# A change to a kernel

A Trainium2 kernel in Tile. Each change is traced through the code before it is run; then its result is given, and at the end why.

## The inputs

From the reference program:

~~~python
D_MODEL = 1024
BATCH = 1
SEQ = 256
DEPTH = 2
HEAD_DIM = 64
NSA_HEADS = 8
NSA_KV_HEADS = 2
NSA_GROUP = NSA_HEADS // NSA_KV_HEADS
RET_HEADS = 8
CMP_BLOCK = 32
CMP_STRIDE = 16
CMP_HIDDEN = 256
SEL_BLOCK = 64
N_SELECT = 16
N_LOCAL_SEL = 2
WINDOW = 512
Q_BLOCK = 128
RET_CHUNK = 128
D_FF = 3584
N_EXPERTS = 8
TOP_K = 2
PLE_DIM = 256
EPS = 1e-6
NEG_INF = -1e30
BIG = 1e9
N_DENSE = (DEPTH + 1) // 2
N_MOE = DEPTH // 2
NSA_Q_COLS = NSA_HEADS * HEAD_DIM
NSA_KV_COLS = NSA_KV_HEADS * HEAD_DIM
NSA_GATE_COLS = 3 * NSA_HEADS
RET_COLS = RET_HEADS * HEAD_DIM
SPLIT_SIZES = (NSA_Q_COLS,) + (NSA_KV_COLS,) * 6 + (NSA_GATE_COLS,) + (RET_COLS,) * 4
IN_COLS = NSA_Q_COLS + 6 * NSA_KV_COLS + NSA_GATE_COLS + 4 * RET_COLS
MIX_WIDTH = NSA_Q_COLS + RET_COLS
kernel_name = "hybrid_nsa_retention_moe_ple"
_drawn_inputs = setup_inputs
def setup_inputs(seed: int = 0) -> dict:
    key = jax.random.key(seed)
    k = jax.random.split(key, 21)
    nrm = lambda kk, shape, scale: jax.random.normal(kk, shape, jnp.float32) * scale
    gain = lambda kk, shape: 1.0 + 0.01 * jax.random.normal(kk, shape, jnp.float32)
    return {
        "x": nrm(k[0], (BATCH, SEQ, D_MODEL), 1.0),
        "p": nrm(k[1], (DEPTH, BATCH, SEQ, PLE_DIM), 1.0),
        "w_in": nrm(k[2], (DEPTH, D_MODEL, IN_COLS), D_MODEL ** -0.5),
        "w_out": nrm(k[3], (DEPTH, MIX_WIDTH, D_MODEL), MIX_WIDTH ** -0.5),
        "g_mix": gain(k[4], (DEPTH, D_MODEL)),
        "g_ffn": gain(k[5], (DEPTH, D_MODEL)),
        "g_ple": gain(k[6], (DEPTH, D_MODEL)),
        "g_final": gain(k[7], (D_MODEL,)),
        "cmp_pos": nrm(k[8], (DEPTH, 2, CMP_BLOCK, HEAD_DIM), 0.1),
        "cmp_w1": nrm(k[9], (DEPTH, 2, CMP_BLOCK, HEAD_DIM, CMP_HIDDEN), (CMP_BLOCK * HEAD_DIM) ** -0.5),
        "cmp_w2": nrm(k[10], (DEPTH, 2, CMP_HIDDEN, HEAD_DIM), CMP_HIDDEN ** -0.5),
        "ret_gn": gain(k[11], (DEPTH, RET_COLS)),
        "ffn_gate": nrm(k[12], (N_DENSE, D_MODEL, D_FF), D_MODEL ** -0.5),
        "ffn_up": nrm(k[13], (N_DENSE, D_MODEL, D_FF), D_MODEL ** -0.5),
        "ffn_down": nrm(k[14], (N_DENSE, D_FF, D_MODEL), D_FF ** -0.5),
        "moe_router": nrm(k[15], (N_MOE, D_MODEL, N_EXPERTS), D_MODEL ** -0.5),
        "moe_gate": nrm(k[16], (N_MOE, N_EXPERTS, D_MODEL, D_FF), D_MODEL ** -0.5),
        "moe_up": nrm(k[17], (N_MOE, N_EXPERTS, D_MODEL, D_FF), D_MODEL ** -0.5),
        "moe_down": nrm(k[18], (N_MOE, N_EXPERTS, D_FF, D_MODEL), D_FF ** -0.5),
        "ple_proj": nrm(k[19], (DEPTH, PLE_DIM, D_MODEL), PLE_DIM ** -0.5),
        "ple_gate": nrm(k[20], (DEPTH, D_MODEL, D_MODEL), D_MODEL ** -0.5),
    }
def setup_inputs(seed=0):
    import zlib
    import numpy as np
    out = dict(_drawn_inputs(seed))
    spreads = {}
    factors = {'g_ple': 200.0, 'g_final': 188.901, 'ret_gn': 10.033, 'g_ffn': 5.103, 'cmp_pos': 3.239}
    for name, (base, spread) in spreads.items():
        noise = np.random.default_rng([zlib.crc32(name.encode()), seed]).standard_normal(out[name].shape)
        drawn = base * np.exp(spread * noise) if base else spread * noise
        out[name] = __import__('jax').numpy.asarray(drawn.astype(out[name].dtype))
    for name, factor in factors.items():
        out[name] = (out[name] * factor).astype(out[name].dtype)
    return out
~~~

## The kernel

This version passes the check below. Parts that the changes do not touch are left out, as marked.

~~~python
from contextlib import ExitStack
import numpy as np
import concourse.bass as bass
import concourse.tile as tile
from concourse import mybir
from concourse._compat import with_exitstack
F32 = mybir.dt.float32
F32R = mybir.dt.float32r
I32 = mybir.dt.int32
AF = mybir.ActivationFunctionType
ALU = mybir.AluOpType
AX = mybir.AxisListType
S, D, FF, NE, PLE = 256, 1024, 3584, 8, 256
DEPTH = 2
KC = D // 128
NT = S // 128
FCH = FF // 512
CAP = 128
# ... lines 19 to 23 left out
def shape_constants():
    c = {}
    c["ident"] = np.eye(128, dtype=np.float32)
    p = np.arange(128)[:, None]
    k = np.arange(256)[None, :]
    dist = (128 + p - k).astype(np.float64)
    c["dist"] = np.where(dist >= 0, dist, BIG).astype(np.float32)
# ... lines 31 to 36 left out
    c["qscale"] = qs.reshape(128, 4)
    c["slopes"] = sl.reshape(128, 16)
# ... lines 39 to 49 left out
    c["cdist"] = np.where(ok, dc, BIG).astype(np.float32).reshape(128, 32)
    c["cmask"] = ok.astype(np.float32).reshape(128, 32)
    comb = np.zeros((4, 2, 16, 2, 16), np.float32)
    for g in range(2):
        for i in range(15):
            comb[:, g, i, g, i] = 1.0
    comb[:, 0, 15, :, :15] = 1.0
    c["comb"] = comb.reshape(128, 32)
    vm = np.zeros((4, 2, 16, 4, 2), np.float32)
    for a in range(4):
        for g in range(2):
            vm[a, g, :, a, g] = 1.0
    c["vmask"] = vm.reshape(128, 8)
    c["tri"] = (np.arange(128)[:, None] < np.arange(128)[None, :]).astype(np.float32)
# ... lines 64 to 70 stand in the diff
    for n in names:
        at[n] = (o, o + small[n].shape[1])
        o = at[n][1]
    return c, at
@with_exitstack
def trunk(ctx: ExitStack, tc: tile.TileContext, a, cst, at, out, stop=None):
    nc = tc.nc
    ctx.enter_context(nc.allow_non_contiguous_dma(reason="strided parameter loads")) if hasattr(
        nc, "allow_non_contiguous_dma") else None
    base = ctx.enter_context(tc.tile_pool(name="base", bufs=1))
    rawp = ctx.enter_context(tc.tile_pool(name="rawp", bufs=RAWS))
    hip = ctx.enter_context(tc.tile_pool(name="hip", bufs=PARTS))
    lop = ctx.enter_context(tc.tile_pool(name="lop", bufs=PARTS))
    nrm = ctx.enter_context(tc.tile_pool(name="nrm", bufs=1))
    small = ctx.enter_context(tc.tile_pool(name="small", bufs=2))
    psw = ctx.enter_context(tc.tile_pool(name="psw", bufs=4, space=bass.MemoryType.PSUM))
    psa = ctx.enter_context(tc.tile_pool(name="psa", bufs=4, space=bass.MemoryType.PSUM))
    def bank(n=512):
        w = psw.tile([128, 512], F32, name="w")
        return w
    def acc():
        w = psa.tile([128, 512], F32, name="acc")
        return w
# ... lines 94 to 99 stand in the diff
    one = small.tile([128, 128], F32, name="diag")
    nc.vector.memset(one, 1.0)
    nc.vector.tensor_copy(tri[:, 1], one)
    ones = tri[:, 1].bitcast(F32)
    rt = base.tile([128, KC, NE], F32, name="rt")
    def residual_in(N):
        nc.sync.dma_start(h[:, 0], a["x"][0, 0:128, :])
        nc.scalar.dma_start(ident, cst["pack"][:, 0:128])
        N.gains()
        for n in range(2):
            N.half(0, n)
    def rest_in(N):
        nc.sync.dma_start(h[:, 1], a["x"][0, 128:256, :])
        for n in range(2):
            N.half(1, n)
        nc.sync.dma_start(pack[:, 128:], cst["pack"][:, 128:])
        rows = nrm.tile([128, 128], F32, name="junk")
        nc.vector.memset(rows, 0.0)
        nc.scalar.dma_start(rows[0:8], a["ret_gn"].rearrange("i (c p) -> (i c) p", p=128))
        nc.scalar.dma_start(rows[8:72], a["cmp_pos"].rearrange("i k (j a) d -> (i k j) (a d)", a=2))
        return rows
    def transpose_rows(rows):
        pg = bank()
        nc.tensor.transpose(pg[:, 0:128], rows, ident)
        nc.scalar.copy(gT, pg[:, 0:128])
        nc.scalar.copy(tri[:, 0], K["tri"])
    marks = {}
    def load(src, shape):
        n = shape[0] * shape[1]
        raw = rawp.tile([128, 2048], F32, name="raw")
        v = raw[:, :n].rearrange("p (a b) -> p a b", b=shape[1])
        nc.sync.dma_start(v, src)
        return raw, v
    def order(i, before):
        if before is not None:
            tc.add_manual_dep(i.ins, before.ins.name,
# ... lines 136 to 157 stand in the diff
        order(nc.tensor.matmul(o, l[0], r[0], start=start, stop=False, skip_group_check=skip), behind)
        nc.tensor.matmul(o, l[0], r[1], start=False, stop=False, skip_group_check=skip)
        nc.tensor.matmul(o, l[1], r[0], start=False, stop=stop, skip_group_check=skip)
    def pair(x, *ix):
        return x[0].__getitem__(ix), x[1].__getitem__(ix)
    def rsqrt(v, n):
# ... lines 164 to 175 left out
    class Norm:
        def __init__(self, src):
            self.src = src
            self.g = nrm.tile([128, D], F32, name="gb")
            self.x = None
            self.ss = small.tile([128, NT, 2], F32, name="ss")
        def gains(self):
            nc.sync.dma_start(self.g, bass.AP(tensor=self.src.tensor, offset=self.src.offset, ap=[[0, 128], [1, D]]))
            return self
        def half(self, t, n):
            if self.x is None:
                self.x = nrm.tile([128, NT, D], F32, name="xn")
            ns = slice(n * 512, (n + 1) * 512)
            marks["x"] = nc.vector.tensor_tensor(self.x[:, t, ns], h[:, t, ns], self.g[:, ns], op=ALU.mult)
            junk = nrm.tile([128, 512], F32, name="junk")
            nc.scalar.activation(junk, h[:, t, ns], AF.Square, scale=1.0 / 32.0, accum_out=self.ss[:, t, n:n + 1])
        def begin(self):
            self.hi = nrm.tile([128, KC, S], F32R, name="xhi")
            self.lo = nrm.tile([128, KC, S], F32R, name="xlo")
            return self.hi, self.lo
        def tile(self, t):
            q = slice(t * 128, (t + 1) * 128)
            for b in range(KC // 4):
                p = bank()
                for j in range(4):
                    k = 4 * b + j
                    nc.tensor.transpose(p[:, j * 128:(j + 1) * 128], self.x[:, t, k * 128:(k + 1) * 128], ident)
                pv = p.rearrange("p (k s) -> p k s", k=4)
                ks = slice(4 * b, 4 * b + 4)
                nc.scalar.copy(self.hi[:, ks, q], pv)
                nc.vector.tensor_tensor(self.lo[:, ks, q], pv, self.hi[:, ks, q].bitcast(F32), op=ALU.subtract)
        def factors(self, t, times=()):
# ... lines 208 to 219 left out
            for j, c in enumerate((1.0,) + tuple(times)):
                nc.vector.tensor_scalar(r[:, j:j + 1], y, c * -3.0 / 256.0, None, op0=ALU.mult)
            return [r[:, j:j + 1] for j in range(1 + len(times))]
    def along(rs):
        p = bank()
        for t in range(NT):
            d = small.tile([128, 128], F32, name="diag")
            nc.vector.tensor_scalar(d, ident, rs[t], None, op0=ALU.mult)
            nc.tensor.matmul(p[:, t * 128:(t + 1) * 128], ones, d, start=True, stop=True)
        R = nrm.tile([128, S], F32, name="R")
        nc.vector.tensor_copy(R, p[:, 0:S])
        return R
    def to_pair(pool, src, shape, name, bufs=None):
        hi = pool.tile(shape, F32R, name=name + "h", bufs=bufs)
        lo = pool.tile(shape, F32R, name=name + "l", bufs=bufs)
        nc.scalar.copy(hi, src)
        nc.vector.tensor_tensor(lo, src, hi.bitcast(F32), op=ALU.subtract)
        return hi, lo
    def accumulate(src, nk, lhs, finish, early=None):
        po = [[acc(), acc()] for t in range(NT)]
        nu = nk // 2
        def one(t, n, u, kk, w):
            k = 2 * u + kk
            mm3(po[t][n], lhs(k, t), part(w, kk, slice(n * 512, (n + 1) * 512)),
                start=(k == 0), stop=(k == nk - 1))
        held = []
        for u in range(nu):
            w = weights(src(u), (2, 1024))
            held.append((u, w))
            if u < nu - 2 and not (early and u == 0):
                for t in range(NT):
                    if early and t:
                        early()
                        early = None
                    for v, w in held:
# ... lines 255 to 257 left out
                held = []
                yield
        for t in range(NT):
            for n in range(2):
                for u, w in held:
# ... lines 263 to 265 left out
    def residual(N, rs=None):
        def finish(t, n, p):
# ... lines 268 to 272 left out
            N.half(t, n)
        return finish
    def mixer(i, pool, N, after, between, then):
        x = N.begin()
        N.tile(0)
# ... lines 278 to 281 left out
        def proj_t(w, jobs):
            for u in range(2):
                for kk in range(4):
                    for o, sl, first in jobs:
                        mm3(o, part(w[u], kk, sl), pair(x, slice(None), 4 * u + kk),
                            start=(u == 0 and kk == 0 and first), stop=(u == 1 and kk == 3), skip=True)
        def proj(w, jobs, us=(0, 1), behind=None):
            for u in us:
                for kk in range(4):
                    for o, sl, t, first in jobs:
                        mm3(o, pair(x, slice(None), 4 * u + kk, slice(t * 128, (t + 1) * 128)),
                            part(w[u], kk, sl),
# ... lines 294 to 299 stand in the diff
            proj(w, [(o, slice(0, 512), t, True)])
            if t == 0:
                between()
                N.tile(1)
                f = [N.factors(t, (-1.0, 0.5, 0.125)) for t in range(NT)]
# ... lines 305 to 310 left out
        proj_t(w, [(pk[j], slice(j * 128, (j + 1) * 128), j % 2 == 0) for j in range(4)])
# ... lines 312 to 327 left out
        for br, src in ((2, pk[0]), (1, pk[1])):
            kz[br] = pool.tile([128, 2, S], F32, name=f"kz{br}")
            nc.gpsimd.memset(kz[br], 0.0)
            for g in range(2):
                gp = slice(g * 64, (g + 1) * 64)
                nc.vector.tensor_tensor(kz[br][gp, g], src[gp], R[gp], op=ALU.mult)
        w = cols(1024, 512)
        pq = [bank(), bank()]
        proj_t(w, [(pq[c // 2][:, (c % 2) * 256:(c % 2 + 1) * 256], slice(c * 128, (c + 1) * 128), c % 2 == 0)
                   for c in range(4)])
        qT = pool.tile([128, 4, S], F32, name="qT")
        for c in range(4):
            nc.vector.scalar_tensor_tensor(qT[:, c], pq[c // 2][:, (c % 2) * 256:(c % 2 + 1) * 256],
                                           K["qscale"][:, c:c + 1], R, op0=ALU.mult, op1=ALU.mult)
# ... lines 342 to 344 left out
        for kv in range(2):
            pu = acc()
            wv = a["cmp_w1"][i, kv].rearrange("(j a) d n -> (a d) j n", a=2)
            for u in range(2):
                raw, v = load(wv[:, 8 * u:8 * u + 8, :], (8, 256))
# ... lines 350 to 357 left out
            us.append(b)
        w = cols(1536, 280)
        pv = [acc(), acc()]
        jobs = [(pv[t][:, 0:280], slice(0, 280), t, True) for t in range(NT)]
        proj(w, jobs, (0,))
        pt = bank()
        for kv in range(2):
            for c in range(2):
                o = (kv * 2 + c) * 32
                nc.tensor.matmul(pt[:, o:o + 32], us[kv][:, c * 128:(c + 1) * 128], K["comb"], start=True, stop=True)
# ... lines 368 to 396 left out
        nc.vector.tensor_tensor(vb, pvr[:, None, 0:64].to_broadcast([128, 8, 64]),
                                K["vmask"][:, :, None].to_broadcast([128, 8, 64]), op=ALU.mult)
# ... lines 399 to 405 left out
        for t in range(NT):
            nc.vector.tensor_tensor(lc[:, t].rearrange("p c g n -> p (c g) n"),
                                    ps[:, t * 128:(t + 1) * 128].rearrange("p (h n) -> p h n", n=16),
                                    K["cdist"][:, None, t * 16:(t + 1) * 16].to_broadcast([128, 8, 16]), op=ALU.add)
        mc = pool.tile([128, 16], F32, name="mc")
        lcv = lc.rearrange("p t c g n -> p (t c g) n")
        nc.vector.tensor_tensor(lcv, lcv, K["slopes"][:, :, None].to_broadcast([128, 16, 16]), op=ALU.mult)
# ... lines 413 to 415 left out
        cm = K["cmask"].rearrange("p (t n) -> p t n", n=16)
# ... lines 417 to 427 left out
        for t in range(NT):
# ... lines 429 to 431 left out
            for bi, br in enumerate((2, 1)):
                for g in range(2):
                    P = pool.tile([128, 4, nk], F32, name="P", bufs=3)
                    mn = small.tile([128, 4], F32, name="mn")
                    sm = small.tile([128, 4], F32, name="sm")
                    for c2 in range(2):
# ... lines 438 to 443 left out
                        for j in range(2):
                            c = 2 * c2 + j
                            nc.vector.tensor_tensor_reduce(P[:, c], plv[:, j], K["dist"][:, 256 - nk:256], slope(g, c),
                                                           3e38, ALU.add, ALU.min, mn[:, c:c + 1])
                            nc.scalar.activation(P[:, c], P[:, c], AF.Exp, bias=mn[:, c:c + 1], scale=-1.0,
                                                 accum_out=sm[:, c:c + 1])
                    nc.vector.tensor_scalar(sm, sm, 1e-30, None, op0=ALU.max)
                    nc.vector.reciprocal(sm, sm)
                    nc.vector.tensor_tensor(sm, sm, gv[:, t, br, :, g], op=ALU.mult)
                    for c in range(4):
                        nc.vector.tensor_scalar(P[:, c], P[:, c], sm[:, c:c + 1], None, op0=ALU.mult)
                    for kc in range(t + 1):
                        pp = acc()
                        for c in range(4):
                            nc.tensor.transpose(pp[:, c * 128:(c + 1) * 128], P[:, c, kc * 128:(kc + 1) * 128], ident)
                        pT = pool.tile([128, 512], F32, name="pT", bufs=2)
                        if (g + kc) % 2:
                            nc.vector.tensor_copy(pT, pp)
                        else:
                            nc.scalar.copy(pT, pp)
# ... lines 464 to 466 left out
            if t == 0:
                ppt = acc()
                for t2 in range(NT):
                    nc.tensor.transpose(ppt[:, t2 * 128:(t2 + 1) * 128], lc[:, t2].rearrange("p c g n -> p (c g n)"), ident)
                pcT = pool.tile([128, NT, 128], F32, name="us0")
                nc.scalar.copy(pcT.rearrange("p t q -> p (t q)"), ppt[:, 0:256])
# ... lines 473 to 479 stand in the diff
        wq = cols(1816, 512)
        wb = [bank(), bank()]
        proj_t(wq, [(wb[c // 2][:, (c % 2) * 256:(c % 2 + 1) * 256], slice(c * 128, (c + 1) * 128), c % 2 == 0)
                    for c in range(4)])
        qrT = pool.tile([128, 4, S], F32, name="qrT")
# ... lines 485 to 488 left out
        proj_t(wk, [(wb[c // 2][:, (c % 2) * 256:(c % 2 + 1) * 256], slice(c * 128, (c + 1) * 128), c % 2 == 0)
                    for c in range(4)])
        krT = nrm.tile([128, 4, S], F32, name="gb")
# ... lines 492 to 495 left out
        jobs = [(wb[t], slice(0, 512), t, True) for t in range(2)]
        proj(wg_, jobs, (0,))
        proj(wg_, jobs, (1,), qk)
        sg = pool.tile([128, NT, 512], F32, name="qT")
        for t in range(NT):
            th = pool.tile([128, 512], F32, name="th")
            nc.scalar.activation(th, wb[t], AF.Tanh, scale=f[t][2])
            nc.vector.scalar_tensor_tensor(sg[:, t], th, 1.0, wb[t], op0=ALU.add, op1=ALU.mult)
        dec = nrm.tile([128, 2048], F32, name="xn")
# ... lines 505 to 526 left out
        for t in range(NT):
            p = acc()
            for hd in range(8):
                c, s = hd // 2, hd % 2
                e = slice(hd * 64, hd * 64 + 64)
# ... lines 532 to 543 left out
            cen.append(ce)
        mr_ = [pool.tile([128, 4, S], F32R, name=z) for z in ("vr", "xs")]
        wo = a["w_out"][i].rearrange("(k p) n -> p k n", p=128)
        prod = accumulate(lambda u: wo[:, 2 * u:2 * u + 2, :], KC,
                            lambda k, t: (pair(mns[t], slice(None), k) if k < 4 else
                                          pair(mr_, slice(None), k - 4, slice(t * 128, (t + 1) * 128))),
                            residual(after()))
        next(prod)
        next(prod)
        for t in range(NT):
# ... lines 554 to 558 left out
            nc.vector.tensor_tensor(cf, cf, sg[:, t], op=ALU.mult)
            p = bank()
            for c in range(4):
                nc.tensor.transpose(p[:, c * 128:(c + 1) * 128], cf[:, c * 128:(c + 1) * 128], ident)
# ... lines 563 to 571 left out
    def dense(i, pool, keep, N, after):
        x = N.begin()
        N.tile(0)
        N.tile(1)
        f = i // 2
        wg = a["ffn_gate"][f].rearrange("(k p) n -> p k n", p=128)
        wu = a["ffn_up"][f].rearrange("(k p) n -> p k n", p=128)
        wd = a["ffn_down"][f].rearrange("(k p) n -> p k n", p=128)
        def up(m):
            pb = {}
            for nm, src in (("g", wg), ("u", wu)):
                pb[nm] = [bank(), bank()]
                for u in range(2):
                    w = weights(src[:, 4 * u:4 * u + 4, m * 512:(m + 1) * 512], (4, 512))
                    for c in range(4):
                        o = pb[nm][c // 2][:, (c % 2) * 256:(c % 2 + 1) * 256]
                        for kk in range(4):
                            mm3(o, part(w, kk, slice(c * 128, (c + 1) * 128)),
                                pair(x, slice(None), 4 * u + kk), start=(u == 0 and kk == 0 and c % 2 == 0),
# ... lines 591 to 594 left out
            for c2 in range(2):
                sg = pool.tile([128, 512], F32, name="fs", bufs=2)
                nc.vector.tensor_tensor(sg.rearrange("p (c s) -> p c s", c=2), pb["g"][c2].rearrange("p (c s) -> p c s", c=2),
                                        R[0][:, None, :].to_broadcast([128, 2, S]), op=ALU.mult)
                nc.scalar.activation(sg, sg, AF.Silu)
                pr = pool.tile([128, 512], F32, name="fp", bufs=2)
                nc.vector.tensor_tensor(pr, sg, pb["u"][c2], op=ALU.mult)
                hs.append(to_pair(pool, pr, [128, 512], "fh", bufs=4))
            return hs
        H, rs, R = {}, [], []
        def scales():
            rs.extend(N.factors(t)[0] for t in range(NT))
            R.append(along(rs))
        def lhs(k, t):
            o = (k % 2) * 256 + t * 128
            return pair(H[k // 4][(k // 2) % 2], slice(None), slice(o, o + 128))
        down = accumulate(lambda u: wd[:, 2 * u:2 * u + 2, :], 4 * FCH, lhs, residual(after(), rs))
        for m in range(FCH):
            H[m] = up(m)
            if m:
                next(down)
                next(down)
        pp = ple_proj(i, pool, keep)
        for _ in down:
            pass
        return pp
    def ple_proj(i, pool, keep, name="pT", bufs=1):
        pin = nrm.tile([128, NT, PLE], F32, name="junk")
        nc.sync.dma_start(pin, a["p"][i, 0].rearrange("(t p) d -> p t d", p=128))
        pb = bank()
        for c in range(2):
            for t in range(NT):
                nc.tensor.transpose(pb[:, c * 256 + t * 128:c * 256 + (t + 1) * 128],
                                    pin[:, t, c * 128:(c + 1) * 128], ident)
        pT = to_pair(pool, pb, [128, 512], name, bufs)
        w = weights(a["ple_proj"][i].rearrange("(k p) n -> p k n", p=128), (2, 1024))
        pp = keep.tile([128, NT, D], F32, name="pp")
        for t in range(NT):
            for n in range(2):
                o = bank()
                for kk in range(2):
                    mm3(o, pair(pT, slice(None), slice(kk * 256 + t * 128, kk * 256 + (t + 1) * 128)),
                        part(w, kk, slice(n * 512, (n + 1) * 512)), start=(kk == 0), stop=(kk == 1))
                nc.scalar.activation(pp[:, t, n * 512:(n + 1) * 512], o, AF.Copy, scale=0.5)
        return pp
    def ple(i, pool, N, pp, after):
        x = N.begin()
        N.tile(0)
        nxt = after()
        rs = []
        def second():
            N.tile(1)
# ... lines 647 to 653 stand in the diff
            nc.vector.tensor_tensor(hs, hs, g, op=ALU.add)
            nxt.half(t, n)
# ... lines 656 to 662 stand in the diff
        rs = []
        gates = pool.tile([128, NT, NE, 2], F32, name="gate")
        pos = pool.tile([128, NT, NE], F32, name="pos")
        ovi = pool.tile([128, 1], I32, name="ovi")
        pl = acc()
        sel = pool.tile([128, NT, NE], F32R, name="sel")
        lg = pool.tile([128, NT, NE], F32, name="lg")
# ... lines 670 to 676 stand in the diff
            for b in range(KC // 4):
                p = bank()
# ... lines 679 to 685 stand in the diff
            marks["lT"] = nc.scalar.copy(lT[:, q], pl[0:NE, q])
# ... lines 687 to 692 stand in the diff
            mine = lg[:, t, :, None].to_broadcast([128, NE, NE])
            other = lg[:, t, None, :].to_broadcast([128, NE, NE])
            nc.vector.tensor_tensor(c1, other, mine, op=ALU.is_gt)
            nc.vector.tensor_tensor(c2, other, mine, op=ALU.is_equal)
            nc.vector.tensor_tensor(c2, c2, tie, op=ALU.mult)
            nc.vector.tensor_tensor(c1, c1, c2, op=ALU.add)
            nc.vector.tensor_reduce(rk, c1, axis=AX.X, op=ALU.add)
            marks["sel"] = nc.vector.tensor_scalar(sel[:, t], rk, 1.5, None, op0=ALU.is_lt)
            pp = bank()[:, 0:NE]
            nc.tensor.matmul(pp, tri[:, 0], sel[:, t], start=True, stop=(t == 0))
            if t:
                nc.tensor.matmul(pp, tri[:, 1], sel[:, 0], start=False, stop=True)
            nc.vector.scalar_tensor_tensor(pos[:, t], pp, 1.0, sel[:, t].bitcast(F32), op0=ALU.add, op1=ALU.mult)
            nc.vector.tensor_scalar(pos[:, t], pos[:, t], -1.0, None, op0=ALU.add)
        pc = bank()[:, 0:NE]
        for t in range(NT):
            nc.tensor.matmul(pc, tri[:, 1], sel[:, t], start=(t == 0), stop=(t == NT - 1))
        nc.vector.tensor_reduce(ovi, pc, axis=AX.X, op=ALU.max)
        for t in range(NT):
            nc.scalar.copy(xhi[:, t], N.x[:, t])
            nc.vector.tensor_tensor(xlo[:, t], N.x[:, t], xhi[:, t].bitcast(F32), op=ALU.subtract)
        def weigh():
# ... lines 715 to 717 left out
            nc.vector.tensor_tensor(gate, lg, mx[:, :, None].to_broadcast([128, NT, NE]), op=ALU.subtract)
            nc.scalar.activation(gate, gate, AF.Exp)
            nc.vector.tensor_tensor(gate, gate, sel.bitcast(F32), op=ALU.mult)
            nc.vector.tensor_reduce(mx, gate, axis=AX.X, op=ALU.add)
            nc.vector.reciprocal(mx, mx)
            nc.vector.tensor_tensor(gate, gate, mx[:, :, None].to_broadcast([128, NT, NE]), op=ALU.mult)
            for t in range(NT):
                nc.vector.tensor_copy(gates[:, t, :, 1], rs[t].to_broadcast([128, NE]))
# ... lines 726 to 738 stand in the diff
            G[2] = gs = xp.tile([128, 2, 3], F32, name="gs", bufs=3)
            p = bank()
            for j in range(2):
                for t in range(NT):
                    nc.tensor.matmul(p[:, 2 * j:2 * j + 2], sm[:, t, j].bitcast(F32), gates[:, t, 2 * e2 + j],
# ... lines 744 to 746 left out
        def back(G):
            sm = G[0]
            G[1] = sT = xp.tile([128, 2, S], F32R, name="selt")
            p = bank()
            for j in range(2):
                for t in range(NT):
                    nc.tensor.transpose(p[:, j * 256 + t * 128:j * 256 + (t + 1) * 128], sm[:, t, j].bitcast(F32), ident)
            nc.scalar.copy(sT.rearrange("p j s -> p (j s)"), p)
        def gather(G, k2, both=False):
            sm, _, _, xg = G
            for v, src in enumerate((xhi, xlo)):
                p = bank()
                for kk in range(2):
                    k = 2 * k2 + kk
                    for t in range(NT):
                        nc.tensor.matmul(p[:, kk * 256:(kk + 1) * 256], src[:, t, k * 128:(k + 1) * 128],
                                         sm[:, t].rearrange("p j s -> p (j s)"), start=(t == 0), stop=(t == NT - 1))
                pk = p.rearrange("p (k j s) -> p k j s", k=2, j=2)
                for j in range(2):
                    dst = xg[j][v][:, 2 * k2:2 * k2 + 2]
                    if both and v:
# ... lines 768 to 786 stand in the diff
                for kk in range(a):
                    yield a * u + kk, part(w, kk)
        def column(src, e, m, xg, ahead=None):
            o = bank()
            for k, w in stretches(src[e, :, :, m * 512:(m + 1) * 512], KC, 512):
                if ahead is not None and k % 2 == 0:
                    ahead(k // 2)
                mm3(o, pair(xg[e % 2], slice(None), k), w, start=(k == 0), stop=(k == KC - 1))
            return o
        def turn(sg):
# ... lines 797 to 803 stand in the diff
                    mm3(pd[n], pair(hT, slice(None), slice(c * 128, (c + 1) * 128)),
                        pair(w, slice(None), slice(n * 512, (n + 1) * 512)),
                        start=(m == 0 and c == 0), stop=(m == FCH - 1 and c == 3))
        def leave(p, g, y):
            nc.scalar.activation(y[0], p, AF.Copy, scale=g)
            nc.vector.scalar_tensor_tensor(y[1], p, g, y[0].bitcast(F32), op0=ALU.mult, op1=ALU.subtract)
        def scatter(st, y, hs):
            p = bank()[:, 0:hs.shape[-1]]
            nc.tensor.matmul(p, st, y[0], start=True, stop=False)
            nc.tensor.matmul(p, st, y[1], start=False, stop=True)
            nc.vector.tensor_tensor(hs, p, hs, op=ALU.add)
        def tiles(e, y, sT, after=None):
            for t in range(NT):
                for n in range(2):
                    scatter(sT[:, e % 2, t * 128:(t + 1) * 128], y[n], h[:, t, n * 512:(n + 1) * 512])
# ... lines 819 to 832 stand in the diff
                nc.sync.dma_start(raw, src)
                nc.scalar.copy(w[0], raw)
                nc.vector.tensor_tensor(w[1], raw, w[0].bitcast(F32), op=ALU.subtract)
            for e in range(NE):
                for t in range(NT):
                    nc.vector.tensor_scalar(sm[:, t, 0], K["slots"], float(CAP), pos[:, t, e:e + 1],
                                            op0=ALU.add, op1=ALU.is_equal)
                p = bank()
                for t in range(NT):
                    nc.tensor.transpose(p[:, t * 128:(t + 1) * 128], sm[:, t, 0].bitcast(F32), ident)
                nc.scalar.copy(st, p[:, 0:S])
                p = bank()
                for t in range(NT):
                    nc.tensor.matmul(p[:, 0:2], sm[:, t, 0].bitcast(F32), gates[:, t, e], start=(t == 0), stop=(t == NT - 1))
                nc.vector.tensor_copy(gs[:, 0, 0:2], p[:, 0:2])
                nc.vector.tensor_tensor(gs[:, 0, 2:3], gs[:, 0, 0:1], gs[:, 0, 1:2], op=ALU.mult)
                for v, src in enumerate((xhi, xlo)):
                    for k in range(KC):
                        p = bank()
                        for t in range(NT):
                            nc.tensor.matmul(p[:, 0:128], src[:, t, k * 128:(k + 1) * 128], sm[:, t, 0],
                                             start=(t == 0), stop=(t == NT - 1))
                        nc.scalar.copy(xg[:, v, k], p[:, 0:128])
                for m in range(FCH):
                    po = []
                    for src in (wg, wu):
                        po.append(bank())
                        for k in range(KC):
                            fetch(src[e, :, k, m * 512:(m + 1) * 512])
                            mm3(po[-1], (xg[:, 0, k], xg[:, 1, k]), w, start=(k == 0), stop=(k == KC - 1))
                    nc.scalar.activation(sg, po[0], AF.Silu, scale=gs[:, 0, 1:2])
                    nc.vector.tensor_tensor(sg, sg, po[1], op=ALU.mult)
                    p = bank()
                    for c in range(4):
                        nc.tensor.transpose(p[:, c * 128:(c + 1) * 128], sg[:, c * 128:(c + 1) * 128], ident)
                    nc.scalar.copy(fh[0], p)
                    nc.vector.tensor_tensor(fh[1], p, fh[0].bitcast(F32), op=ALU.subtract)
                    for c in range(4):
                        for n in range(2):
                            fetch(wd[e, :, 4 * m + c, n * 512:(n + 1) * 512])
                            mm3(pd[n], pair(fh, slice(None), slice(c * 128, (c + 1) * 128)), w,
                                start=(m == 0 and c == 0), stop=(m == FCH - 1 and c == 3))
                for b in range(4):
# ... lines 876 to 888 stand in the diff
        weigh()
        for e in range(NE):
            if e == 3:
                flag = nc.values_load(ovi[0:1, 0:1], min_val=0, max_val=S)
                with tc.If(flag > CAP):
                    spill()
            G = nxt if e % 2 == 0 else G
            pd = [acc(), acc()]
            for m in range(FCH):
                og = column(wg, e, m, G[3], None if e or m else ahead)
                if G[2] is None:
                    factors(0, G)
                if prev is not None:
                    pe, pm, psg, ppd, g = prev
                    hT = turn(psg)
                if left is not None:
# ... lines 905 to 923 stand in the diff
                        y = nrm.tile([128, 2, 2, 512], F32R, name="xn")
                        y = [(y[:, n, 0], y[:, n, 1]) for n in range(2)]
# ... lines 926 to 935 stand in the diff
        tiles(e, y, G[1], N2.half)
    def finish():
        for t in range(NT):
            nc.sync.dma_start(out[0, t * 128:(t + 1) * 128, :], h[:, t])
    def row(name, i):
        return a[name][i:i + 1, :]
    box = {"mix": Norm(row("g_mix", 0))}
    residual_in(box["mix"])
    rows = []
    nc.sync.dma_start(rt, a["moe_router"][0].rearrange("(k p) e -> p k e", p=128))
    def later(key, src):
        def make():
            box[key] = Norm(src).gains()
# ... lines 949 to 955 stand in the diff
                  (lambda: transpose_rows(rows[0])) if i == 0 else lambda: None)
        if stop == f"mix{i}":
# ... lines 958 to 973 stand in the diff
            ple(i, pool if i % 2 else open_pool("plep"), box["ple"], pp,
                later("mix", row("g_mix", i + 1) if i + 1 < DEPTH else a["g_final"]))
        if stop == f"ple{i}":
            return finish()
    N = box["mix"]
    for t in range(NT):
        r = N.factors(t)[0]
        for n in range(2):
            y = N.x[:, t, n * 512:(n + 1) * 512]
# ... lines 983 to 987 left out
def arrays_of(inputs):
# ... lines 989 to 991 left out
    q = q.reshape(DEPTH, D, 2, 4, 64).transpose(0, 1, 3, 2, 4).reshape(DEPTH, D, 512)
    a["w_in"] = np.concatenate((vr, kw, ks, kc, vc, q, vs, vw, gl, qr, kr, gr), axis=2)
    w = a["w_out"].copy()
    w[:, :512] = a["w_out"][:, :512].reshape(DEPTH, 2, 4, 64, D).transpose(0, 2, 1, 3, 4).reshape(DEPTH, 512, D)
    a["w_out"] = w
    return a
def build(nc, a, stop=None):
    feed = {}
    def dram(name, v):
        feed[name] = v
        return nc.dram_tensor(name, v.shape, mybir.dt.from_np(v.dtype), kind="ExternalInput").ap()
    args = {n: dram("in_" + n, v) for n, v in a.items()}
    cs, at = shape_constants()
    cst = {n: dram("cst_" + n, v) for n, v in cs.items()}
    out = nc.dram_tensor("out_y", (1, S, D), F32, kind="ExternalOutput").ap()
    with tile.TileContext(nc) as tc:
        trunk(tc, args, cst, at, out, stop=stop)
# ... lines 1009 to 1016 left out
~~~

## The check

Each version is built for the chip and then run in the instruction-level simulator with its race detector on. The run must end, and the outputs must be finite and agree with the reference within bounds. A version can fail by a data race, a semaphore race, a deadlock, NaN or inf, wrong values, a read of memory that it has not written, or a refusal by the build. The simulator fills memory that was never written with NaN and refuses most reads of bytes that still belong to an earlier tile. Tile gives a tile its slot at its first write; tiles of one tag take their slots in the order in which the code first writes them, while other ready work may be reordered; a deadlock over slots is found when the kernel is built. The race detector takes semaphore waits and drains, with what follows from them, as order. Queue order serves between TensorE's matmuls and transposes, except in the row-tile case below; on another engine it does not order a compute instruction's write after an earlier compute instruction's read, whatever the distance. It also counts as data races, when nothing orders them, two engines on one PSUM bank and 32-partition quadrant, reads included; two matmuls from different row tiles of one tiling mode into one bank and quadrant; and two Pool instructions in which different Q7 cores both read or both write the same 16 partitions, the cores being counted from each operand's start partition. A wait on an engine's compute instruction covers its earlier compute instructions. Most reads of SBUF or PSUM bytes last written under another tensor's name are refused, padding included.

## Change 1, to the kernel above

~~~diff
--- before.py
+++ after.py
@@ -64,7 +64,7 @@
     c["slots"] = np.broadcast_to(np.arange(128, dtype=np.float32)[None], (128, 128)).copy()
     e = np.arange(8)
     c["tie"] = np.broadcast_to((e[None, :] < e[:, None]).astype(np.float32).reshape(1, 64), (128, 64)).copy()
-    names = ("ident", "qscale", "slopes", "cdist", "cmask", "comb", "vmask", "dist", "tri", "slots", "tie")
+    names = ("ident", "qscale", "slopes", "cdist", "cmask", "comb", "vmask", "dist", "tri", "tie", "slots")
     small = {n: c.pop(n) for n in names}
     c["pack"] = np.concatenate([small[n] for n in names], axis=1)
     at, o = {}, 0
@@ -94,6 +94,7 @@
     h = base.tile([128, NT, D], F32, name="h")
     pack = base.tile([128, cst["pack"].shape[1]], F32, name="pack")
     K = {n: pack[:, o0:o1] for n, (o0, o1) in at.items()}
+    K["free"] = pack[:, at["qscale"][0]:at["qscale"][0] + 512]
     ident = K["ident"]
     gT = base.tile([128, 128], F32, name="gT")
     tri = base.tile([128, 2, 128], F32R, name="tri")
@@ -136,22 +137,22 @@
                               mybir.DependencyInfo(mybir.DependencyClass.NoSync, mybir.DependencyReason.DATA),
                               reason="order")
         return i
-    def split(raws, shape, cuts=2, behind=()):
+    def split(raws, shape, behind=()):
         n = shape[0] * shape[1]
         hi = hip.tile([128, 2048], F32R, name="hi")
         lo = lop.tile([128, 2048], F32R, name="lo")
-        m = n // len(raws)
-        for j in range(cuts):
-            o = j * n // cuts
-            c = slice(o, o + n // cuts)
-            raw = raws[o // m][:, o % m:o % m + n // cuts]
+        o = 0
+        for j, raw in enumerate(raws):
+            c = slice(o, o + raw.shape[1])
+            o += raw.shape[1]
             b = behind[j] if j < len(behind) else (None, None)
             order(nc.scalar.copy(hi[:, c], raw), b[0])
             order(nc.vector.tensor_tensor(lo[:, c], raw, hi[:, c].bitcast(F32), op=ALU.subtract), b[1])
         return tuple(x[:, :n].rearrange("p (a b) -> p a b", b=shape[1]) for x in (hi, lo))
     def weights(src, shape, cuts=2, behind=()):
         raw, _ = load(src, shape)
-        return split([raw], shape, cuts, behind)
+        m = shape[0] * shape[1] // cuts
+        return split([raw[:, j * m:(j + 1) * m] for j in range(cuts)], shape, behind)
     def part(w, kk, cols=slice(None)):
         return pair(w, slice(None), kk, cols)
     def mm3(o, l, r, start, stop, skip=False, behind=None):
@@ -294,6 +295,7 @@
                             start=(u == 0 and kk == 0 and first), stop=(u == 1 and kk == 3), skip=True, behind=behind)
                         behind = None
         w = cols(0, 512)
+        mn0 = [pool.tile([128, 4, 128], F32R, name=z) for z in ("mnh", "mnl")]
         vr = pool.tile([128, NT, 512], F32, name="vr")
         for t in range(NT):
             o = bank()
@@ -473,7 +475,7 @@
             for c in range(4):
                 nc.tensor.matmul(pov[:, c], vb[:, 2 * c:2 * c + 2].rearrange("p g d -> p (g d)"), pcT[:, t],
                                  start=False, stop=(c == 3), skip_group_check=True)
-            mn_ = [pool.tile([128, 4, 128], F32R, name=z) for z in (("kz1", "kz2") if t else ("mnh", "mnl"))]
+            mn_ = [pool.tile([128, 4, 128], F32R, name=z) for z in ("kz1", "kz2")] if t else mn0
             nc.scalar.copy(mn_[0], pov)
             nc.vector.tensor_tensor(mn_[1], pov, mn_[0].bitcast(F32), op=ALU.subtract)
             mns.append(mn_)
@@ -647,7 +649,7 @@
             rs.extend(N.factors(t, (0.5,)) for t in range(NT))
         wg = a["ple_gate"][i].rearrange("(k p) n -> p k n", p=128)
         def finish(t, n, p):
-            g = pool.tile([128, 512], F32, name="fs", bufs=2)
+            g = pool.tile([128, 512], F32, name="fs", bufs=2 - i % 2)
             nc.scalar.activation(g, p, AF.Tanh, scale=rs[t][1])
             nc.vector.scalar_tensor_tensor(g, g, 1.0, pp[:, t, n * 512:(n + 1) * 512], op0=ALU.add, op1=ALU.mult)
             hs = h[:, t, n * 512:(n + 1) * 512]
@@ -656,7 +658,7 @@
         for _ in accumulate(lambda u: wg[:, 2 * u:2 * u + 2, :], KC,
                             lambda k, t: pair(x, slice(None), k, slice(t * 128, (t + 1) * 128)), finish, second):
             pass
-    def moe(i, pool, N, N2, aside):
+    def moe(i, pool, N, after, aside):
         f = i // 2
         xhi = nrm.tile([128, NT, D], F32R, name="xhi")
         xlo = nrm.tile([128, NT, D], F32R, name="xlo")
@@ -670,7 +672,6 @@
         lT = nrm.tile([NE, S], F32, name="R")
         tie = K["tie"].rearrange("p (e f) -> p e f", f=NE)
         plt = []
-        cmp = pool.tile([128, NT, 3, NE, NE], F32, name="selt")
         for t in range(NT):
             q = slice(t * 128, (t + 1) * 128)
             xt = []
@@ -679,7 +680,7 @@
                 for j in range(4):
                     k = 4 * b + j
                     nc.tensor.transpose(p[:, j * 128:(j + 1) * 128], N.x[:, t, k * 128:(k + 1) * 128], ident)
-                xt.append(pool.tile([128, 4, 128], F32, name=("fs", "fhh")[t], bufs=2))
+                xt.append(pool.tile([128, 4, 128], F32, name=("fs", "fhh", "fhl", "selm")[2 * t + b]))
                 marks["xt"] = nc.scalar.copy(xt[b].rearrange("p j s -> p (j s)"), p)
             for k in range(KC):
                 nc.tensor.matmul(pl[0:NE, q], rt[:, k, :], xt[k // 4][:, k % 4], start=(k == 0), stop=(k == KC - 1))
@@ -687,6 +688,7 @@
             rs.append(N.factors(t)[0])
             plt.append(bank()[:, 0:NE])
             nc.tensor.transpose(plt[t], lT[:, q], ident[0:NE, 0:NE])
+        cmp = pool.tile([128, NT, 3, NE, NE], F32, name="fs")
         for t in range(NT):
             nc.vector.tensor_scalar(lg[:, t], plt[t], rs[t], None, op0=ALU.mult)
             c1, c2, rk = cmp[:, t, 0], cmp[:, t, 1], cmp[:, t, 2, 0]
@@ -726,13 +728,14 @@
         wg, wu = (a[n][f].rearrange("e (k p) n -> e p k n", p=128) for n in ("moe_gate", "moe_up"))
         wd = a["moe_down"][f].rearrange("e (k p) n -> e p k n", p=128)
         xp = pool
-        def select(e2):
-            sm = xp.tile([128, NT, 2, 128], F32R, name="selm")
+        def chosen():
+            return xp.tile([128, NT, 2, 128], F32R, name="selm")
+        def select(e2, sm):
             for t in range(NT):
                 for j in range(2):
                     marks["selm"] = nc.vector.tensor_scalar(sm[:, t, j], K["slots"], pos[:, t, 2 * e2 + j:2 * e2 + j + 1],
                                                             None, op0=ALU.is_equal)
-            xg = [[xp.tile([128, KC, 128], F32R, name="xg" + z, bufs=3) for z in "hl"] for j in range(2)]
+            xg = [[xp.tile([128, KC, 128], F32R, name=f"xg{(2 * e2 + j) % 3}{z}") for z in "hl"] for j in range(2)]
             return [sm, None, None, xg]
         def factors(e2, G):
             sm = G[0]
@@ -768,19 +771,21 @@
                         nc.vector.tensor_copy(dst, pk[:, :, j])
                     else:
                         nc.scalar.copy(dst, pk[:, :, j])
-        early, cuts, count = [], [1], [0]
+        early, cuts, count, held = [], [1], [0], {}
         def fetch(src, raws):
-            m = src.shape[1] // len(raws)
-            for j, raw in enumerate(raws):
-                nc.sync.dma_start(raw.rearrange("p (a b) -> p a b", b=src.shape[2]), src[:, j * m:(j + 1) * m])
+            k = 0
+            for raw in raws:
+                v = raw.rearrange("p (a b) -> p a b", b=512)
+                nc.sync.dma_start(v, src[:, k:k + v.shape[1]])
+                k += v.shape[1]
             return raws
         def stretches(src, rows, n):
             a = 2048 // n
             for u in range(rows // a):
                 v = src[:, a * u:a * u + a, :]
                 how = (2, early.pop(0)) if early else (cuts[0],)
-                if count[0] in spare:
-                    w = split(fetch(v, spare[count[0]]()), (a, n), 2, *how[1:])
+                if count[0] in held:
+                    w = split(held[count[0]], (a, n))
                 else:
                     w = weights(v, (a, n), *how)
                 count[0] += 1
@@ -797,7 +802,7 @@
             p = bank()
             for c in range(4):
                 nc.tensor.transpose(p[:, c * 128:(c + 1) * 128], sg[:, c * 128:(c + 1) * 128], ident)
-            return to_pair(xp, p, [128, 512], "fh", bufs=2)
+            return to_pair(xp, p, [128, 512], "fh")
         def down(e, m, hT, pd):
             for c, w in stretches(wd[e, :, 4 * m:4 * m + 4, :], 4, D):
                 for n in range(2):
@@ -819,14 +824,14 @@
                     if after is not None:
                         after(t, n)
         def spill():
-            sm = xp.tile([128, NT, 2, 128], F32R, name="selm")
+            sm = chosen()
             st = nrm.tile([128, S], F32R, name="R")
             gs = xp.tile([128, 2, 3], F32, name="gs", bufs=3)
             xg = nrm.tile([128, 2, KC, 128], F32R, name="xn")
             raw = nrm.tile([128, 512], F32, name="junk")
             wt = xp.tile([128, 3, 512], F32R, name="pp")
-            sg = xp.tile([128, 512], F32, name="fs", bufs=2)
-            fh = [xp.tile([128, 512], F32R, name="fh" + z, bufs=2) for z in "hl"]
+            sg = xp.tile([128, 512], F32, name="fs")
+            fh = [xp.tile([128, 512], F32R, name="fh" + z) for z in "hl"]
             pd = [acc(), acc()]
             w, y = (wt[:, 0], wt[:, 1]), (wt[:, 2, 0:256], wt[:, 2, 256:512])
             def fetch(src):
@@ -876,13 +881,15 @@
                     leave(pd[b // 2][:, (b % 2) * 256:(b % 2 + 1) * 256], gs[:, 0, 2:3], y)
                     for t in range(NT):
                         scatter(st[:, t * 128:(t + 1) * 128], y, h[:, t, b * 256:(b + 1) * 256])
-        xg = [xp.tile([128, 1024], F32, name="xg" + z, bufs=3) for z in "hl"]
-        spare = {0: lambda: xg, 11: lambda: [xp.tile([128, 2048], F32, name="pp")],
-                 12: lambda: [nrm.tile([128, 2048], F32, name="xn")]}
         prev = left = None
-        G = nxt = select(0)
+        G = nxt = select(0, chosen())
         late = marks["lT"], marks["selm"]
         early += [((None, marks["mr"]),) * 2, ((marks["xt"], marks["x"]), late), (late, late), (), (), ()]
+        spare = [[xp.tile([128, 1024], F32, name="xg2" + z) for z in "hl"], [nrm.tile([128, 2048], F32, name="xn")],
+                 [nrm.tile([128, 1024], F32, name="gb"), nrm.tile([128, 512], F32, name="junk"),
+                  xp.tile([128, 512], F32, name="selt")], [xp.tile([128, 2048], F32, name="pp")],
+                 [xp.tile([128, 1536], F32, name="space"), K["free"]]]
+        held.update((6 * m - 2, fetch(wg[0, :, 0:4, m * 512:(m + 1) * 512], v)) for m, v in enumerate(spare, 2))
         def ahead(k2):
             for b in ((0, 1), (2,), (3,), ())[k2]:
                 gather(G, b, True)
@@ -905,19 +912,17 @@
                     tiles(*left)
                     left = None
                 ou = column(wu, e, m, G[3])
-                sg = xp.tile([128, 512], F32, name="fs", bufs=2)
+                sg = xp.tile([128, 512], F32, name="fs")
                 nc.scalar.activation(sg, og, AF.Silu, scale=G[2][:, e % 2, 1:2])
                 nc.vector.tensor_tensor(sg, sg, ou, op=ALU.mult)
-                if m == 2 and e % 2 == 0:
+                if m == 0 and e % 2:
                     back(G)
                 if e % 2 and e + 1 < NE:
                     if m == 1:
-                        nxt = select(e // 2 + 1)
+                        nxt = select(e // 2 + 1, chosen())
                         factors(e // 2 + 1, nxt)
                     elif 2 <= m < 6:
                         gather(nxt, m - 2)
-                if e == NE - 1 and m == 2:
-                    aside(xp)
                 if prev is not None:
                     down(pe, pm, hT, ppd)
                     if pm == FCH - 1:
@@ -926,10 +931,13 @@
                         for n in range(2):
                             leave(ppd[n], g[2][:, pe % 2, 2:3], y[n])
                         left = (pe, y, g[1])
+                if e == NE - 1 and m == 2:
+                    N2 = after()
+                    aside(xp)
                 prev = (e, m, sg, pd, G)
         cuts[0] = 2
         down(e, m, turn(sg), pd)
-        y = [xp.tile([128, 2, 512], F32R, name="xg" + z, bufs=3) for z in "hl"]
+        y = [xp.tile([128, 2, 512], F32R, name=f"xg{NE % 3}{z}") for z in "hl"]
         y = [(v[:, 0], v[:, 1]) for v in y]
         for n in range(2):
             leave(pd[n], G[2][:, e % 2, 2:3], y[n])
@@ -949,7 +957,7 @@
             return box[key]
         return make
     for i in range(DEPTH):
-        with tc.tile_pool(name="mixp", bufs=1) as pool:
+        with tc.tile_pool(name="mixp", bufs=1, reuse_waits="tile") as pool:
             N = box["mix"]
             mixer(i, pool, N, later("ffn", row("g_ffn", i)),
                   (lambda: rows.append(rest_in(N))) if i == 0 else lambda: None,
@@ -958,16 +966,15 @@
             return finish()
         with ExitStack() as ctx1:
             def open_pool(name):
-                return ctx1.enter_context(tc.tile_pool(name=name, bufs=1))
+                return ctx1.enter_context(tc.tile_pool(name=name, bufs=1, reuse_waits="tile"))
             if i % 2 == 0:
                 keep = open_pool("keep")
-                with tc.tile_pool(name="ffnp", bufs=1) as pool:
+                with tc.tile_pool(name="ffnp", bufs=1, reuse_waits="tile") as pool:
                     pp = dense(i, pool, keep, box["ffn"], later("ple", row("g_ple", i)))
             else:
                 pool = open_pool("moep")
                 kept = []
-                later("ple", row("g_ple", i))()
-                moe(i, pool, box["ffn"], box["ple"], lambda xp: kept.append(ple_proj(i, xp, pool, "fh", 2)))
+                moe(i, pool, box["ffn"], later("ple", row("g_ple", i)), lambda xp: kept.append(ple_proj(i, xp, pool, "fh")))
                 pp = kept[0]
             if stop == f"ffn{i}":
                 return finish()
~~~

### Trace

1. The hunks in order.
 - `names`: "tie" now precedes "slots" in `pack`.
 - `K["free"]`: 512 columns of `pack` from `qscale`.
 - `split`/`weights`: pieces follow the raws; `cuts` moves to `weights`.
 - mixer: `mnh`/`mnl` objects are created earlier.
 - ple: tag `fs` gets `2 - i % 2` buffers.
 - moe: takes `after`; `xt` tags become fs, fhh, fhl, selm; `cmp` moves from selt to fs.
 - `chosen()`/`select(e2, sm)`; xg tags become xg0..xg2, one buffer each.
 - `fetch`/`held`: five prefetched weight stretches.
 - `turn`: `fh` at one buffer.
 - `spill`: `sm = chosen()`, `sg` on `fs` and `fh` at one buffer.
 - `spare` list: xg2, xn, gb+junk+selt, pp, space+free.
 - loop: `back(G)` moves from `m == 2 and e % 2 == 0` to `m == 0 and e % 2`; `N2 = after()` and `aside` move after `down`.
 - final `y` on xg2; pools gain `reuse_waits="tile"`.

2. `K["free"]` width. After ident (128) come qscale 4, slopes 16, cdist 32, cmask 32, comb 32, vmask 8, dist 256, tri 128: 508 columns. Does 512 cover live constants? It runs 4 columns into "tie", the next name, and leaves "slots" untouched. `tie` is last read in the ranking loop, before the fetch in code, and no second MoE layer exists. The mixers that read the others are finished. `tri` was copied to its own tile. The DMA is a tracked write to `pack`, so it waits for those readers, and the split reads it under the same name. Harmless.

3. `split` shapes. (2,1024) with cuts 2 gives two 1024-column pieces; cuts 1 gives one of 2048. The spare raws sum to 1024+1024, 2048, 1024+512+512, 2048, 1536+512: always 2048. `fetch` views 1024 columns as 2 rows of 512, 512 as 1 row and 1536 as 3, and `k` ends at 4. Other callers of `split` in omitted lines (the compressor's 350 to 357) cannot be seen.

4. `held` keys are 6m-2: 10, 16, 22, 28, 34. For e=0, m=0 consumes counts 0 to 3 (wg, wu; no down). m=1 consumes 4 to 9: wg 4,5, wu 6,7, down 8,9. m=2 starts at 10, m=6 at 34. Each key meets the first half of `wg[0]` at its own m, which is what `wg[0, :, 0:4, m*512:...]` fetched. By then `early`, six entries, is empty.

5. xg tags, one slot each. select(0) takes 0,1; select(1) takes 2,0 at e=1; select(2) takes 1,2 at e=3; select(3) takes 0,1 at e=5; the final `y` takes 2. Does any overwrite a live expert? At e=1 the live one is 1; at e=3 it is 0; at e=5 it is 2; at the end 2 was last used at e=5. The spare on xg2 is read at count 10, before e=1. No conflict.

6. nrm tags. Spare xn follows the xhi/xlo copies of `N.x`, and `y` on xn comes only at e=1. Spare gb follows the gain's last read in `N.half`; the new `Norm` writes gb at e=7. Junk is read at count 22, selt likewise, and `back` first writes selt at e=1. `make` returns `box[key]`, so `N2` is bound and `box["ple"]` exists for `ple`.

7. The moved `back`, ordinary trips. At e=1, m=0, `back(G)` sets G[1] before `left = (pe, y, g[1])`; G is the same list for e=0 and e=1. At e=1, m=1, `nxt = select(e // 2 + 1, chosen())` writes the next `selm` after `back` read the old one. selt is rewritten at e=3, m=0, after expert 1's `tiles` at e=2, m=1. With no spill in the picture this part holds.

8. Now e=3, where `spill()` stands before the m loop. Who still needs `selm` there? Select(1) wrote it during e=1; at e=2 `G = nxt`, and at e=3 G is the same. Its remaining reader is `nc.tensor.transpose(... sm[:, t, j].bitcast(F32), ident)` inside `back(G)`, now at e=3, m=0, after `spill()` in the code. Formerly it ran at e=2, m=2.
 `spill` does `sm = chosen()`, tag `selm`, in `moep` with `bufs=1`. Its first write, the `tensor_scalar` on `K["slots"]`, needs the single slot, whose release waits for that later `back`.

9. Could the scheduler run that `back` first? `back` transposes into `p = bank()`, tag `w`. Spill's bank tiles come earlier in the code under that tag and are first written in code order. Spill's first bank is written by transposing its own `sm`. So: spill `sm` write, after old `selm` release, after `back` transposes, after spill's first bank write, after spill `sm` write. The cycle closes; also the `If` body is a discrete unit and cannot be interleaved with outside instructions.

10. Tag `fs` inside spill. At e=3's start `prev = (2, 6, sg, pd, G)`, and that `sg` is read by `turn(psg)` at e=3, m=0, again after spill. Spill's `sg = xp.tile([128, 512], F32, name="fs")` now shares one slot where there were two. Its `AF.Silu` write waits for `turn(psg)`, whose `bank()` in turn follows spill's banks. A second cycle of the same form. In the main loop `turn(psg)` precedes the new `sg`, so only spill is caught.

11. Does it matter that the overflow may not occur at run time? The body of `tc.If` is traced and given slots at build whatever the flag's value, so the cycle is there on every input. `fh` in spill is safe: pm=5's hT was consumed at e=2, m=6. `pd` plus spill's pair fill the four psa banks exactly.

12. Remaining: `cmp` on fs follows the `xt` matmuls that read it; `xt` on selm is read before select(0). `aside` after `down` lets `fh` be free. What `reuse_waits="tile"` does is not shown; as named it concerns reuse waits and removes no accessor.

13. Forecast: steps 8 and 9 give a slot cycle on `selm`, certain on every schedule, and step 10 another on `fs`. The build's slot allocation should meet these before any simulated value. A deadlock is expected.

Verdict before the run: it deadlocks (chance of passing: 4 in 100).

### Result

The version deadlocked.

~~~text
DeadlockException: Deadlock detected!
Tile selm_8527 (needed by I-8526, BassTileConditionalBlock from kernel.py::900) is waiting for a slot of tag 'selm' (without tag= or offset=, a tile's tag is its name) of pool 'moep' (bufs=1); all of that tag's slots are held by selm_6916.
Tile hi_18207 (needed by I-18209, InstTensorCopy from kernel.py::149) is waiting for a slot of tag 'hi' (without tag= or offset=, a tile's tag is its name) of pool 'hip' (bufs=3); all of that tag's slots are held by hi_18143, hi_18161, hi_18189.
Tile raw_18448 (needed by I-18449, InstDMACopy from kernel.py::132) is waiting for a slot of tag 'raw' (without tag= or offset=, a tile's tag is its name) of pool 'rawp' (bufs=10); all of that tag's slots are held by raw_18205, raw_18233, raw_18251, raw_18275, raw_18293, raw_18337, raw_18355, raw_18393, raw_18411, raw_18430.
Tile gb_22845 (needed by I-22847, InstDMACopy from kernel.py::184) is waiting for a slot of tag 'gb' (without tag= or offset=, a tile's tag is its name) of pool 'nrm' (bufs=1); all of that tag's slots are held by gb_22202.
If the tiles on a line above must be live at the same time, raise bufs= for their tag or give some of them another tag.
  line 1021, in kernel: feed = build(nc, arrays_of(inputs))
  line 1014, in build: with tile.TileContext(nc) as tc:
~~~

## Trying a fix

Steps 8 and 9 found it: selm_8527 is spill's `sm`, and selm_6916, from `select(1, chosen())`, is the holder. Step 10's `fs` cycle lies behind it. Tags idle there, `selt` and `space`, cure both without more space; the other three message lines are later, stalled work.

~~~diff
--- before.py
+++ after.py
@@ -825,5 +825,5 @@
                         after(t, n)
         def spill():
-            sm = chosen()
+            sm = xp.tile([128, NT, 2, 128], F32R, name="selt")
             st = nrm.tile([128, S], F32R, name="R")
             gs = xp.tile([128, 2, 3], F32, name="gs", bufs=3)
@@ -831,5 +831,5 @@
             raw = nrm.tile([128, 512], F32, name="junk")
             wt = xp.tile([128, 3, 512], F32R, name="pp")
-            sg = xp.tile([128, 512], F32, name="fs")
+            sg = xp.tile([128, 512], F32, name="space")
             fh = [xp.tile([128, 512], F32R, name="fh" + z) for z in "hl"]
             pd = [acc(), acc()]
~~~

`selt` was last read by expert 1's `tiles` at e=2, m=1, and `back` rewrites it only after `spill()`; `space` was last read at count 34. Neither waits for work behind the block. Sizes stay: 512 of 512 and 512 of 1536 columns. The remaining risk is a fault that the deadlock hid, such as values, a race or `reuse_waits`, whose behavior is not printed. Chance of passing: 85 in 100.

The patched version passed the check.

The pass confirms that with `sm` on `selt` and spill's `sg` on `space` the build and the simulated run go through; the patched version was not run on a chip. Nothing printed tells whether `flag` exceeded `CAP` in that run, so the pass need not have tested the values that `spill()` computes. The patch cures the fault for the check and gives up no part of the change. The `fs` hunk was not tested alone. Another place for `selm` is `back(G)` at `m == 2 and e % 2 == 0`, as before the change; `fs` would still need its own mend. That placement was not run, it takes back one hunk, and at e=0 the write of `selt` in `back` would have to wait for the split at count 22, which reads the prefetched weights there.

## Why change 1 failed

The rule that decides is that tiles of one tag are first written in code order, which the check states, while `selm` has one slot, as the message says. The old tile's last read, the transpose in `back(G)`, writes a bank of tag `w` that comes after the banks of `spill()`, and the conditional block is scheduled as one unit. So the read waits for the block, and the block waits for the slot that the read would free.

In the passing kernel the same `If` and `selm` tile stood there, but `back(G)` had read the old tile at e=2, and `fs` had two buffers.

On a chip. The build stops while the instructions are being ordered, so no program exists and nothing reaches a chip.

The trace in hindsight. The forecast of a deadlock was right, by the right cause. Steps 8 and 9 decided it. The recount agrees: 508 columns, keys 10 to 34, xg tags 2,0 then 1,2 then 0,1, and four psa banks at the spill.

The result bears out step 11, since the message names the conditional block as the waiter. The second cycle, step 10's, is not named by the message and was not run by itself; the patched version removes both. Steps 3 and 12 left open the unprinted compressor lines and `reuse_waits="tile"`; the patched version keeps both as they were and passes the check.

To carry over. When a read of a single-buffer tile is moved later, check whether another tile of the same tag, inside a conditional block or not, is now first written in the code between the tile's write and that read. Then check whether the read must wait for work that follows the new tile's first write, for instance because it needs another slot, such as a PSUM bank, that comes after those of a block which holds that write. Make the same check for every tag that loses a buffer.
